# Re-ordering the sync engine's loads in the mix phase and splitting the level-weight load into three gated pieces

A Trainium2 kernel in raw Bass, reviewed for correctness before it was run.

## The reference

~~~python
import math
import jax, jax.numpy as jnp
from jax import lax
import numpy as np
D_MODEL = 1024
BATCH = 1
SEQ = 1024
DEPTH = 1
GRID_W = 64
CTX_LEN = 256
EPS = 1e-6
GLA_HEADS = 4
GLA_DK = D_MODEL // 16
GLA_DV = D_MODEL // 8
GLA_QK = GLA_HEADS * GLA_DK
GLA_V = GLA_HEADS * GLA_DV
GLA_RANK = 16
GLA_TAU = 16.0
GLA_CHUNK = 16
GDN_HEADS = 4
GDN_DK = D_MODEL // 8
GDN_DV = D_MODEL // 8
GDN_QK = GDN_HEADS * GDN_DK
GDN_V = GDN_HEADS * GDN_DV
GDN_CONV_DIM = 2 * GDN_QK + GDN_V
CONV_W = 3
GDN_CHUNK = 64
D_MIX = GLA_V + GDN_V
D_FF = 4 * D_MODEL
PROJ_WIDTHS = (GLA_QK, GLA_QK, GLA_V, GLA_V, GLA_RANK, GDN_CONV_DIM, GDN_V, 2 * GDN_HEADS, 2 * GDN_HEADS)
PROJ_DIM = GLA_QK * 2 + GLA_V * 2 + GLA_RANK + GDN_CONV_DIM + GDN_V + 4 * GDN_HEADS
kernel_name = "hybrid_gla_gdn_prefix_dit"
def rmsnorm(x, g):
    xf = x.astype(jnp.float32)
    y = xf * lax.rsqrt(jnp.mean(xf * xf, axis=-1, keepdims=True) + EPS)
    return (y * g.astype(jnp.float32)).astype(x.dtype)
def l2norm(x):
    return x * lax.rsqrt(jnp.sum(x * x, axis=-1, keepdims=True) + EPS)
def _heads(u, n_heads):
    B, T, _ = u.shape
    return u.reshape(B, T, n_heads, -1).transpose(0, 2, 1, 3)
def short_conv(u, w, rows):
    B, T, C = u.shape
    if rows is not None:
        u = u.reshape(B, rows, GRID_W, C)
    pad = CONV_W // 2
    up = jnp.pad(u, [(0, 0)] * (u.ndim - 2) + [(pad, pad), (0, 0)])
    L = u.shape[-2]
    y = sum(w[i] * up[..., i:i + L, :] for i in range(CONV_W))
    return y.reshape(B, T, C)
def gla_chunked(q, k, v, log_a, S0):
    B, H, T, DK = q.shape
    DV = v.shape[-1]
    C = GLA_CHUNK
    N = T // C
    q = q.reshape(B, H, N, C, DK)
    k = k.reshape(B, H, N, C, DK)
    v = v.reshape(B, H, N, C, DV)
    b = jnp.cumsum(log_a.reshape(B, H, N, C, DK), axis=3)
    b_last = b[:, :, :, -1:, :]
    causal = jnp.tril(jnp.ones((C, C), dtype=bool))[:, :, None]
    diff = b[:, :, :, :, None, :] - b[:, :, :, None, :, :]
    decay = jnp.exp(jnp.where(causal, diff, -jnp.inf))
    scores = jnp.sum(q[:, :, :, :, None, :] * k[:, :, :, None, :, :] * decay, axis=-1)
    intra = jnp.einsum('bhnij,bhnje->bhnie', scores, v)
    dS = jnp.einsum('bhnjd,bhnje->bhnde', k * jnp.exp(b_last - b), v)
    a_chunk = jnp.exp(b_last[:, :, :, 0, :])
    def step(S, inp):
        a_n, dS_n = inp
        return a_n[..., None] * S + dS_n, S
    S_fin, S_prev = lax.scan(step, S0, (jnp.moveaxis(a_chunk, 2, 0), jnp.moveaxis(dS, 2, 0)))
    S_prev = jnp.moveaxis(S_prev, 0, 2)
    inter = jnp.einsum('bhnid,bhnde->bhnie', q * jnp.exp(b), S_prev)
    return (intra + inter).reshape(B, H, T, DV), S_fin
def gdn_chunked(q, k, v, log_alpha, beta, S0):
    B, H, T, DK = q.shape
    DV = v.shape[-1]
    C = GDN_CHUNK
    N = T // C
    q = q.reshape(B, H, N, C, DK)
    k = k.reshape(B, H, N, C, DK)
    v = v.reshape(B, H, N, C, DV)
    beta = beta.reshape(B, H, N, C)
    g = jnp.cumsum(log_alpha.reshape(B, H, N, C), axis=-1)
    g_last = g[..., -1:]
    strict = jnp.tril(jnp.ones((C, C), dtype=bool), -1)
    incl = jnp.tril(jnp.ones((C, C), dtype=bool))
    gdiff = g[..., :, None] - g[..., None, :]
    kk = jnp.einsum('bhnid,bhnjd->bhnij', k, k)
    L = jnp.where(strict, beta[..., :, None] * kk * jnp.exp(jnp.where(strict, gdiff, 0.0)), 0.0)
    A = jnp.eye(C, dtype=L.dtype) + L
    U = lax.linalg.triangular_solve(A, beta[..., None] * v, left_side=True, lower=True, unit_diagonal=True)
    W = lax.linalg.triangular_solve(A, (beta * jnp.exp(g))[..., None] * k, left_side=True, lower=True,
                                    unit_diagonal=True)
    qk = jnp.einsum('bhnid,bhnjd->bhnij', q, k)
    Aqk = jnp.where(incl, qk * jnp.exp(jnp.where(incl, gdiff, 0.0)), 0.0)
    q_dec = q * jnp.exp(g)[..., None]
    k_dec = k * jnp.exp(g_last - g)[..., None]
    a_chunk = jnp.exp(g_last[..., 0])
    def step(S, inp):
        U_n, W_n, Aqk_n, qd_n, kd_n, a_n = inp
        delta = U_n - jnp.einsum('bhcd,bhde->bhce', W_n, S)
        o = jnp.einsum('bhcd,bhde->bhce', qd_n, S) + jnp.einsum('bhij,bhje->bhie', Aqk_n, delta)
        S_new = a_n[..., None, None] * S + jnp.einsum('bhcd,bhce->bhde', kd_n, delta)
        return S_new, o
    xs = tuple(jnp.moveaxis(t, 2, 0) for t in (U, W, Aqk, q_dec, k_dec, a_chunk))
    S_fin, o = lax.scan(step, S0, xs)
    return jnp.moveaxis(o, 0, 2).reshape(B, H, T, DV), S_fin
def prepare_mixers(h, w_in, w_lr, b_lr, conv_w, a_log, dt_bias, rows):
    f32 = jnp.float32
    B, T, _ = h.shape
    p = h @ w_in
    splits = np.cumsum(PROJ_WIDTHS)[:-1].tolist()
    q_a, k_a, v_a, g_a, r_a, qkv_b, g_b, a_b, beta_b = jnp.split(p, splits, axis=-1)
    gla_q = _heads(q_a.astype(f32), GLA_HEADS) * GLA_DK ** -0.5
    gla_k = _heads(k_a.astype(f32), GLA_HEADS)
    gla_v = _heads(v_a.astype(f32), GLA_HEADS)
    lr = jnp.einsum('btr,zrk->zbtk', r_a, w_lr) + b_lr[:, None, None, :]
    gla_log_a = (jax.nn.log_sigmoid(lr.astype(f32)) / GLA_TAU)
    gla_log_a = gla_log_a.reshape(2, B, T, GLA_HEADS, GLA_DK).transpose(0, 1, 3, 2, 4)
    qkv = jax.nn.silu(short_conv(qkv_b, conv_w, rows)).astype(f32)
    q_b, k_b, v_b = jnp.split(qkv, [GDN_QK, 2 * GDN_QK], axis=-1)
    gdn_q = l2norm(_heads(q_b, GDN_HEADS)) * GDN_DK ** -0.5
    gdn_k = l2norm(_heads(k_b, GDN_HEADS))
    gdn_v = _heads(v_b, GDN_HEADS)
    a = a_b.astype(f32).reshape(B, T, 2, GDN_HEADS)
    log_alpha = -jnp.exp(a_log.astype(f32)) * jax.nn.softplus(a + dt_bias.astype(f32))
    gdn_log_alpha = log_alpha.transpose(2, 0, 3, 1)
    gdn_beta = jax.nn.sigmoid(beta_b.astype(f32).reshape(B, T, 2, GDN_HEADS)).transpose(2, 0, 3, 1)
    return dict(gla_q=gla_q, gla_k=gla_k, gla_v=gla_v, gla_log_a=gla_log_a, gla_g=g_a.astype(f32),
                gdn_q=gdn_q, gdn_k=gdn_k, gdn_v=gdn_v, gdn_log_alpha=gdn_log_alpha, gdn_beta=gdn_beta,
                gdn_g=g_b.astype(f32))
def run_mixers(p, init):
    B = p['gla_q'].shape[0]
    if init is None:
        zg = jnp.zeros((B, GLA_HEADS, GLA_DK, GLA_DV), jnp.float32)
        zd = jnp.zeros((B, GDN_HEADS, GDN_DK, GDN_DV), jnp.float32)
        init = (zg, zg, zd, zd)
    o_gla, o_gdn, fin_gla, fin_gdn = 0.0, 0.0, [], []
    for d in range(2):
        f = (lambda u: jnp.flip(u, axis=2)) if d == 1 else (lambda u: u)
        oa, sa = gla_chunked(f(p['gla_q']), f(p['gla_k']), f(p['gla_v']), f(p['gla_log_a'][d]), init[d])
        ob, sb = gdn_chunked(f(p['gdn_q']), f(p['gdn_k']), f(p['gdn_v']), f(p['gdn_log_alpha'][d]),
                             f(p['gdn_beta'][d]), init[2 + d])
        o_gla = o_gla + f(oa)
        o_gdn = o_gdn + f(ob)
        fin_gla.append(sa)
        fin_gdn.append(sb)
    return o_gla, o_gdn, (fin_gla[0], fin_gla[1], fin_gdn[0], fin_gdn[1])
def merge_heads(o_gla, o_gdn, p, gla_norm_g, gdn_norm_g, w_out, dtype):
    B, _, T, _ = o_gla.shape
    ya = rmsnorm(o_gla, gla_norm_g).transpose(0, 2, 1, 3).reshape(B, T, GLA_V) * jax.nn.silu(p['gla_g'])
    yb = rmsnorm(o_gdn, gdn_norm_g).transpose(0, 2, 1, 3).reshape(B, T, GDN_V) * jax.nn.silu(p['gdn_g'])
    return jnp.concatenate([ya, yb], axis=-1).astype(dtype) @ w_out
def sq_relu_mlp(h, w1, w2):
    return jnp.square(jax.nn.relu(h @ w1)) @ w2
def setup_inputs(seed: int = 0) -> dict:
    key = jax.random.key(seed)
    ks = jax.random.split(key, 20)
    f32 = jnp.float32
    def nrm(k, shape, scale):
        return jax.random.normal(k, shape, f32) * scale
    x = nrm(ks[0], (BATCH, SEQ, D_MODEL), 1.0)
    c = nrm(ks[1], (BATCH, D_MODEL), 1.0)
    ctx = nrm(ks[2], (BATCH, CTX_LEN, D_MODEL), 1.0)
    c_ctx = nrm(ks[3], (D_MODEL,), 1.0)
    w_ada = nrm(ks[4], (DEPTH, D_MODEL, 6 * D_MODEL), 0.5 * D_MODEL ** -0.5)
    b_ada = nrm(ks[5], (DEPTH, 6 * D_MODEL), 0.01)
    norm1_g = 1.0 + nrm(ks[6], (DEPTH, D_MODEL), 0.02)
    norm2_g = 1.0 + nrm(ks[7], (DEPTH, D_MODEL), 0.02)
    w_in = nrm(ks[8], (DEPTH, D_MODEL, PROJ_DIM), D_MODEL ** -0.5)
    gla_w_lr = nrm(ks[9], (DEPTH, 2, GLA_RANK, GLA_QK), GLA_RANK ** -0.5)
    gla_b_lr = nrm(ks[10], (DEPTH, 2, GLA_QK), 0.1)
    gdn_conv_w = nrm(ks[11], (DEPTH, CONV_W, GDN_CONV_DIM), CONV_W ** -0.5)
    gdn_a_log = jnp.log(jax.random.uniform(ks[12], (DEPTH, 2, GDN_HEADS), f32, 1.0, 16.0))
    dt = jnp.exp(jax.random.uniform(ks[13], (DEPTH, 2, GDN_HEADS), f32, math.log(1e-3), math.log(1e-1)))
    gdn_dt_bias = dt + jnp.log(-jnp.expm1(-dt))
    gla_norm_g = 1.0 + nrm(ks[14], (DEPTH, GLA_DV), 0.02)
    gdn_norm_g = 1.0 + nrm(ks[15], (DEPTH, GDN_DV), 0.02)
    w_out = nrm(ks[16], (DEPTH, D_MIX, D_MODEL), D_MIX ** -0.5)
    w_ff1 = nrm(ks[17], (DEPTH, D_MODEL, D_FF), D_MODEL ** -0.5)
    w_ff2 = nrm(ks[18], (DEPTH, D_FF, D_MODEL), D_FF ** -0.5)
    final_norm_g = 1.0 + nrm(ks[19], (D_MODEL,), 0.02)
    return {"x": x, "c": c, "ctx": ctx, "c_ctx": c_ctx, "w_ada": w_ada, "b_ada": b_ada,
            "norm1_g": norm1_g, "norm2_g": norm2_g, "w_in": w_in, "gla_w_lr": gla_w_lr,
            "gla_b_lr": gla_b_lr, "gdn_conv_w": gdn_conv_w, "gdn_a_log": gdn_a_log,
            "gdn_dt_bias": gdn_dt_bias, "gla_norm_g": gla_norm_g, "gdn_norm_g": gdn_norm_g,
            "w_out": w_out, "w_ff1": w_ff1, "w_ff2": w_ff2, "final_norm_g": final_norm_g}
def reference(x, c, ctx, c_ctx, w_ada, b_ada, norm1_g, norm2_g, w_in, gla_w_lr, gla_b_lr, gdn_conv_w,
              gdn_a_log, gdn_dt_bias, gla_norm_g, gdn_norm_g, w_out, w_ff1, w_ff2, final_norm_g):
    B, T, _ = x.shape
    rows = T // GRID_W
    xc = ctx
    silu_c = jax.nn.silu(c)
    silu_cc = jax.nn.silu(c_ctx)
    for l in range(DEPTH):
        last = l == DEPTH - 1
        mod_x = (silu_c @ w_ada[l] + b_ada[l])[:, None, :]
        mod_c = silu_cc @ w_ada[l] + b_ada[l]
        sh1x, sc1x, gt1x, sh2x, sc2x, gt2x = jnp.split(mod_x, 6, axis=-1)
        sh1c, sc1c, gt1c, sh2c, sc2c, gt2c = jnp.split(mod_c, 6, axis=-1)
        hx = rmsnorm(x, norm1_g[l]) * (1.0 + sc1x) + sh1x
        hc = rmsnorm(xc, norm1_g[l]) * (1.0 + sc1c) + sh1c
        args = (w_in[l], gla_w_lr[l], gla_b_lr[l], gdn_conv_w[l], gdn_a_log[l], gdn_dt_bias[l])
        p_c = prepare_mixers(hc, *args, None)
        p_x = prepare_mixers(hx, *args, rows)
        oc_gla, oc_gdn, ctx_states = run_mixers(p_c, None)
        ox_gla, ox_gdn, _ = run_mixers(p_x, ctx_states)
        x = x + gt1x * merge_heads(ox_gla, ox_gdn, p_x, gla_norm_g[l], gdn_norm_g[l], w_out[l], x.dtype)
        hx2 = rmsnorm(x, norm2_g[l]) * (1.0 + sc2x) + sh2x
        x = x + gt2x * sq_relu_mlp(hx2, w_ff1[l], w_ff2[l])
        if not last:
            xc = xc + gt1c * merge_heads(oc_gla, oc_gdn, p_c, gla_norm_g[l], gdn_norm_g[l], w_out[l], xc.dtype)
            hc2 = rmsnorm(xc, norm2_g[l]) * (1.0 + sc2c) + sh2c
            xc = xc + gt2c * sq_relu_mlp(hc2, w_ff1[l], w_ff2[l])
    return rmsnorm(x, final_norm_g)
_drawn_inputs = setup_inputs
def setup_inputs(seed=0):
    import zlib
    import numpy as np
    out = dict(_drawn_inputs(seed))
    spreads = {}
    factors = {'ctx': 3.652,
     'c_ctx': 5.712,
     'b_ada': 3.335,
     'norm1_g': 7.681,
     'norm2_g': 19.709,
     'gla_b_lr': 8.0,
     'gla_norm_g': 29.598,
     'gdn_norm_g': 29.979,
     'final_norm_g': 8.16}
    for name, (base, spread) in spreads.items():
        noise = np.random.default_rng([zlib.crc32(name.encode()), seed]).standard_normal(out[name].shape)
        drawn = base * np.exp(spread * noise) if base else spread * noise
        out[name] = __import__('jax').numpy.asarray(drawn.astype(out[name].dtype))
    for name, factor in factors.items():
        out[name] = (out[name] * factor).astype(out[name].dtype)
    return out
~~~

## The kernel before

This version passed the check below.

Parts that the change does not touch are left out, as marked.

~~~python
from contextlib import ExitStack
import numpy as np
import concourse.bass as bass
from concourse import mybir
F32 = mybir.dt.float32
F32R = mybir.dt.float32r
ALU = mybir.AluOpType
ACT = mybir.ActivationFunctionType
AX = mybir.AxisListType
P = 128
D = 1024
KT = D // P
NLAT, NCTX = 1024, 256
NTOK = NLAT + NCTX
TL, TC = NLAT // P, NCTX // P
NT = TL + TC
C = 64
NH = 4
GRID_W = 64
EPS = 1e-6
QK_A, V_A = 256, 512
OFF_QA, OFF_KA, OFF_VA, OFF_GA, OFF_R, OFF_QKV, OFF_GB, OFF_AB = 0, 256, 512, 1024, 1536, 1552, 3088, 3600
RANK = 16
LEVELS = 6
NADA = 6 * D
FF = 4 * D
SCRATCH = "Internal"
GLA_SCALE = (QK_A // NH) ** -0.5
GLA_DECAY = 1.0 / 16.0
GDN_SCALE = P ** -0.5
DEBUG = ()
def pos_of(tile):
    return (tile + TC) % NT
class Alloc:
    def __init__(self, nc, ctx, tag=""):
        self.nc, self.ctx, self.tag, self.sems = nc, ctx, tag, []
    def sb(self, name, shape, dt=F32):
        return self.ctx.enter_context(self.nc.sbuf_tensor(name, shape, dt))
    def ps(self, name, shape, dt=F32):
        return self.ctx.enter_context(self.nc.psum_tensor(name, shape, dt))
    def sem(self, name):
        if not self.sems:
            self.ctx.callback(self.clear_sems)
        self.sems.append(self.nc.alloc_semaphore(name=self.tag + name))
# ... lines 45 to 56 left out
def modulate_phase(nc, A, K, S):
    with ExitStack() as ctx:
        m = Alloc(nc, ctx, "mod_")
        GROUPS = ((0, 2), (2, 2), (4, 2), (6, 1), (7, 1))
        NG = len(GROUPS)
        TOGETHER = ((0, 1), (1, 1), (2, 2), (4, 2), (6, 2), (8, 2))
# ... lines 63 to 93 left out
        HALF = 512
        PIECES = [(0, 0, HALF), (1, 0, HALF), (0, HALF, NTOK), (1, HALF, NTOK), (2, 0, NTOK), (3, 0, NTOK), (4, 0, NTOK),
                  (5, 0, NTOK), (6, 0, NTOK), (7, 0, HALF), (7, HALF, NTOK)]
        BY_ACT = (1, 3, 5, 6)
        T_ACT = 6
        def fulls(x):
            return sum((k in BY_ACT) == (PIECES[x][0] in BY_ACT) for k, _, _ in PIECES[:x + 1])
        def full_piece(eng, op, x, sem):
            k, lo, hi = PIECES[x]
            for v, a, b in ((0, lo, min(hi, NLAT)), (1, max(lo, NLAT), hi)):
                if a < b:
                    last = op(xt[:, k, a:b], sc1[:, k, v:v + 1], K.mod[:, k, v:v + 1])
# ... lines 106 to 146 left out
        def _(act):
# ... lines 148 to 174 left out
            def full(x):
                k, lo, hi = PIECES[x]
                act.wait_ge(sc1_done, [k in range(a, a + n) for a, n in GROUPS].index(True) + 1)
                if hi > HALF:
                    act.wait_ge(t_act, 2 * (NT - T_ACT))
                act.wait_ge(t_dve, 2 * T_ACT)
                full_piece(act, lambda a, s, b: act.activation(a, a, ACT.Identity, scale=s, bias=b), x, hf_act)
            def high(x):
                k, lo, hi = PIECES[x]
                act.wait_ge(hf_act if k in BY_ACT else hf_dve, fulls(x))
                act.activation(K.hhi[:, k, lo:hi], xt[:, k, lo:hi], ACT.Copy).then_inc(hi_done, 1)
            def roots(r):
                t, n = TOGETHER[r]
# ... lines 188 to 223 left out
        def _(dve):
# ... lines 225 to 259 left out
            def full(x):
                k, lo, hi = PIECES[x]
                if hi > HALF:
                    dve.wait_ge(t_act, 2 * (NT - T_ACT))
                dve.wait_ge(t_dve, 2 * T_ACT)
                full_piece(dve, lambda a, s, b: dve.tensor_scalar(a, a, s, b, ALU.mult, ALU.add), x, hf_dve)
            def low(x):
                k, lo, hi = PIECES[x]
                dve.wait_ge(hi_done, x + 1)
                dve.tensor_tensor(K.hlo[:, k, lo:hi], xt[:, k, lo:hi], K.hhi[:, k, lo:hi].bitcast(F32),
                                  ALU.subtract).then_inc(lo_done, 1)
            variance(0)
# ... lines 272 to 375 left out
def project_phase(nc, A, K, S):
    with ExitStack() as ctx:
        m = Alloc(nc, ctx, "proj_")
        W = 256
        UNITS = [("small", 0, 48, 0),
# ... lines 381 to 387 left out
        NU = len(UNITS)
        VA = [un[0] for un in UNITS].index("va")
        LRSEG = (0, 2, 1)
        PW = C + 1
# ... lines 392 to 423 left out
        ss_ready, lnss_done, rs_done, n_done = m.sem("ss_ready"), m.sem("lnss_done"), m.sem("rs_done"), m.sem("n_done")
        tr_ready, tr_out = m.sem("tr_ready"), m.sem("tr_out")
        st_n = [m.sem("st_n0"), m.sem("st_n1")]
        st_tok, st_qk = [m.sem("st_tok0"), m.sem("st_tok1")], m.sem("st_qk")
# ... lines 428 to 435 left out
        SEG = [(0, 512), (512, 512), (1024, 256)]
        LATE0 = 2 * D
        NLATE = (NADA - LATE0) // P
        arow = lr_x[:, :2 * P].rearrange("p (x n) -> p x n", n=P)
        late = [room[:, x:x + KT * P] for x in (0, KT * P, 4 * KT * P)]
        NL = len(late)
# ... lines 442 to 447 left out
        LAST_GATE = NU - 1
# ... lines 449 to 479 left out
        NSTORES = 2 * NT + 4 * TL
        NTR = 3
        TURNS = ((0, 4), (4, 4), (8, 2))
        PART = ((0, 4), (4, 4), (8, 2))
        KIN, QIN = LEVELS, LEVELS + 1
        KINDS = [KIN, QIN] + list(range(LEVELS))
        ITEMS = [(0, kind) for kind in KINDS] + [(2, KIN)] + [(1, kind) for kind in KINDS]
# ... lines 487 to 491 left out
        SUMS_AT = {place(n): i for i, n in enumerate(starts)}
        WEIGH_AT = {place(n + 1): i for i, n in enumerate(starts)}
# ... lines 494 to 504 left out
        def _(sp):
# ... lines 506 to 529 left out
            def store_item(i):
                t0, n, kind, w, _, _ = item(i)
                sp.wait_ge(wt_done, i + 1)
                if kind == KIN:
                    s = pos_of(t0)
                    dst = S["kin"][s:s + n]
                elif kind == QIN:
                    dst = S["qin"][t0:t0 + n]
                else:
                    dst = S["wl"][t0:t0 + n, :, kind]
                w = w.rearrange("p (z t n) -> p z t n", z=2, t=n)
                for z in range(2):
# ... lines 542 to 634 left out
        def _(act):
# ... lines 636 to 646 left out
            def finish_conv(i):
                kind = kinds[i]
                act.wait_ge(conv_done, i + 1)
                if i >= 2:
                    act.wait_ge(n_done, n_norm(i - 1))
                    if n_turn(i - 1):
                        act.wait_ge(tr_ready, NTR * n_turn(i - 1))
                n = NLAT if kind == "q" else NTOK
                table[0] = "silu"
# ... lines 656 to 783 left out
        def _(dve):
# ... lines 785 to 794 left out
            def conv(cn):
# ... lines 796 to 803 left out
                then_step(dve.tensor_scalar(y_sb[:, :n], u_sb[:, :n], w[1], None, ALU.mult))
                for lo, hi, row in ((0, NLAT, GRID_W), (NLAT, NTOK, NCTX)):
                    if lo >= n:
                        continue
                    uu = u_sb[:, lo:hi].rearrange("p (r w) -> p r w", w=row)
                    yy = y_sb[:, lo:hi].rearrange("p (r w) -> p r w", w=row)
                    then_step(dve.scalar_tensor_tensor(yy[:, :, 1:], uu[:, :, :row - 1], w[0], yy[:, :, 1:],
                                                       ALU.mult, ALU.add))
                    last = dve.scalar_tensor_tensor(yy[:, :, :row - 1], uu[:, :, 1:], w[2], yy[:, :, :row - 1],
                                                    ALU.mult, ALU.add)
                    if hi < n:
                        then_step(last)
                last.then_inc(conv_done, 1)
            def norm(cn):
# ... lines 818 to 825 left out
                if 2 <= k < 6:
                    dve.wait_ge(tr_ready, NTR * (k - 1))
                dve.scalar_tensor_tensor(n_sb[:, k % 2, :n], z_sb[:, cn % 2, :n], GDN_SCALE if kind == "q" else 1.0,
                                         sq_sb[:, :n], ALU.mult, ALU.mult).then_inc(n_done, 1)
# ... lines 830 to 834 left out
            def turn_out(cn, groups):
# ... lines 836 to 840 left out
                for r in groups:
                    t0, n = TURNS[r]
                    f = NTR * k + r
                    dve.wait_ge(tr_ready, f + 1)
                    dve.tensor_copy(tok_sb[:, k % 2, t0:t0 + n, :].rearrange("p t n -> p (t n)"),
                                    ps_tr[:, f % 2, :n * P]).then_inc(tr_out, 1)
# ... lines 847 to 960 left out
        def _(pe):
# ... lines 962 to 1010 left out
            def turn(cn, groups):
# ... lines 1012 to 1020 left out
                for r in groups:
# ... lines 1022 to 1025 left out
                    for i in range(n):
                        last = pe.transpose(ps_tr[:, f % 2, i * P:(i + 1) * P], src[:, (t0 + i) * P:(t0 + i + 1) * P],
                                            K.ident[:])
                    last.then_inc(tr_ready, 1)
            for i, (u, kind, j, s) in enumerate(outs):
                b, width = u % 2, UNITS[u][2]
# ... lines 1032 to 1079 left out
def mix_phase(nc, A, K, S):
    LAST = LEVELS - 1
    with ExitStack() as ctx:
# ... lines 1083 to 1100 left out
        gva = m.sb("gva", [P, NH, P])
        wl = m.sb("wl", [P, LEVELS, 2, 2, P])
        kin, kint = m.sb("kin", [P, 2, 2, P]), m.sb("kint", [P, 2, 2, P])
        atg = m.sb("atg", [P, NH, C])
        pd = [m.ps(f"pd{d}", [P, 512]) for d in R2]
# ... lines 1106 to 1114 left out
        ld_rows, ld_eg, ld_kt, ld_vt = m.sem("ld_rows"), m.sem("ld_eg"), m.sem("ld_kt"), m.sem("ld_vt")
        ld_kin, ld_qk, ld_gv, ld_wl = m.sem("ld_kin"), m.sem("ld_qk"), m.sem("ld_gv"), two("ld_wl")
        abs_done, e_done = m.sem("abs_done"), m.sem("e_done")
        bm_done, eb_done, em_done = m.sem("bm_done"), m.sem("eb_done"), m.sem("em_done")
# ... lines 1119 to 1121 left out
        bv_done, kd_done, qd_done = m.sem("bv_done"), m.sem("kd_done"), m.sem("qd_done")
        ks_ready, qs_done, r_done, tr_ready = m.sem("ks_ready"), m.sem("qs_done"), m.sem("r_done"), m.sem("tr_ready")
        dl_done, ds_ready, sta_done, st_done = m.sem("dl_done"), m.sem("ds_ready"), two("sta_done"), two("st_done")
        o_ready, o_out = m.sem("o_ready"), two("o_out")
        sc_ready, acc_step = m.sem("sc_ready"), m.sem("acc_step")
        kt_ready, kt_out, scan_back = m.sem("kt_ready"), m.sem("kt_out"), m.sem("scan_back")
        gs_ready, gs_out, scan = two("gs_ready"), two("gs_out"), m.sem("gla_scan")
        og_ready, og_out = m.sem("og_ready"), m.sem("og_out")
        def after(eng, sem, n):
            if n > 0:
                eng.wait_ge(sem, n)
        def pos(d, s):
            if d == 0:
                return s
            return 11 - s if s >= TC else 1 - s
        def lat(s):
            return s >= TC
        def part(d, n):
            return n if d == 0 else 1 - n
        half = lambda c: slice(c * C, (c + 1) * C)
        head = lambda h: slice(h * P, (h + 1) * P)
        cell = lambda h, z=0: slice(256 * z + h * C, 256 * z + (h + 1) * C)
        bank = lambda b: b[:].rearrange("p (h j) -> p h j", h=NH)
        cells = lambda b, z=0: b[:, 256 * z:256 * (z + 1)].rearrange("p (h j) -> p h j", h=NH)
        def steps(body):
            for it in range(NT + 1):
                body(it if it < NT else None, it - 1 if it else None)
        def view(t, off, dims):
            base = t[:]
            return bass.AP(base.tensor, base.offset + off, [base.ap[0]] + dims)
        block = ctx.enter_context(nc.Block())
        @block.sync
        def _(sp):
            def out_weight(k):
                if k >= 2:
                    sp.wait_ge(wo_scaled, k - 1)
                sp.dma_start(K.wraw[:, k], A["w_out"][k * P:(k + 1) * P]).then_inc(ld_wo[k % 2], 16)
            def keys(s):
                b = s % 2
                after(sp, ks_ready, 2 * (s - 1))
                if lat(s):
                    after(sp, qs_done, 2 * (s - 1 - TC))
                for d in R2:
                    sp.dma_start(kc[b][:, d], S["k"][pos(d, s)]).then_inc(ld_kc[b], 16)
                if lat(s):
                    for d in R2:
                        sp.dma_start(qc[b][:, d], S["q"][pos(d, s)]).then_inc(ld_qc[b], 16)
            def decays(s):
                if s:
                    sp.wait_ge(g0_done[0], s)
                    sp.wait_ge(g0_done[1], s)
                    if lat(s - 1):
                        sp.wait_ge(at_done[0], s - TC)
                        sp.wait_ge(at_done[1], s - TC)
                for kind, dst in ((0, ebc), (1, bbc)):
                    for d in R2:
                        r = d * NT * NH + pos(d, s) * NH
                        for c in R2:
                            sp.dma_start(dst[half(c), part(d, c)],
                                         S["row"][kind, r:r + NH, half(c)].partition_broadcast(C)).then_inc(ld_rows, 16)
            def constants(sem, *pairs):
                for dst, n in pairs:
                    sp.dma_start(dst[:], A[n]).then_inc(sem, 16)
            def query_decays(s):
                after(sp, qd_done, s - TC)
                for d in R2:
                    r = d * NT * NH + pos(d, s) * NH
                    sp.dma_start(egb[:, d], S["row"][2, r:r + NH, :].partition_broadcast(P)).then_inc(ld_eg, 16)
            def values(s):
                after(sp, r_done, 8 * s)
                for n in R2:
                    for d in R2:
                        c = part(d, n)
                        sp.dma_start(vtn[half(c), n], S["vt"][pos(d, s)][half(c)]).then_inc(ld_vt, 16)
            def token_keys(s):
                after(sp, ds_ready, 2 * s)
                for n in R2:
                    for d in R2:
                        c = part(d, n)
                        sp.dma_start(ktn[half(c), n], S["kt"][pos(d, s)][half(c)]).then_inc(ld_kt, 16)
            def linear(s):
                after(sp, kt_ready, s)
                sp.dma_start(kin[:], S["kin"][s]).then_inc(ld_kin, 16)
                if lat(s):
                    n = s - TC
                    after(sp, sc_ready, 2 * n - 1)
                    sp.dma_start(gqk[:], S["gqk"][n]).then_inc(ld_qk, 16)
                    sp.dma_start(wl[:, 0:3], S["wl"][n, :, 0:3]).then_inc(ld_wl[0], 16)
                    after(sp, sc_ready, 2 * n)
                    sp.dma_start(wl[:, 3:6], S["wl"][n, :, 3:6]).then_inc(ld_wl[1], 16)
                after(sp, gs_ready[1], s)
                if lat(s):
                    after(sp, og_ready, s - TC)
                sp.dma_start(gva[:], S["va"][s].rearrange("p (h n) -> p h n", h=NH)).then_inc(ld_gv, 16)
            keys(0)
            decays(0)
            constants(ld_inc, (str_m, "k_str"), (inc_m, "k_inc"))
            constants(ld_lev, (eye, "k_eye"), (lev_m, "k_lev"))
            linear(0)
            values(0)
            token_keys(0)
            constants(ld_sel, (smask, "k_smask"))
            def step(p, r):
                if p is not None:
                    if p + 1 < NT:
                        decays(p + 1)
                    if p:
                        values(p)
                    if p + 1 < NT:
                        keys(p + 1)
                        if lat(p + 1):
                            query_decays(p + 1)
                    if p:
                        token_keys(p)
                    if p + 1 < NT:
                        linear(p + 1)
                    if p == 0:
                        for i, n in enumerate(("gla_norm_g", "gdn_norm_g")):
                            sp.dma_start(ngain[:, i:i + 1], A[n].rearrange("a n -> n a")).then_inc(ld_ngain, 16)
                    if p < KT:
                        out_weight(p)
            steps(step)
        @block.gpsimd
        def _(pool):
            pool.memset(st[:], 0.0).then_inc(init_done, 1)
            def weigh(s):
                pool.wait_ge(ld_rows, 128 * (s + 1))
                if s == 0:
                    pool.wait_ge(ld_inc, 32)
                pool.tensor_tensor(bbc[:], bbc[:], str_m[:].unsqueeze(2).broadcast_to([P, 2, NH, C]),
                                   ALU.mult).then_inc(bm_done, 1)
                pool.wait_ge(bm_done, s + 1)
                pool.wait_ge(e_done, s + 1)
                pool.tensor_tensor(bbc[:], ebc[:], bbc[:], ALU.mult).then_inc(eb_done, 1)
                if lat(s):
                    pool.wait_ge(eb_done, s + 1)
                    pool.tensor_tensor(ebc[:], ebc[:], inc_m[:].unsqueeze(2).broadcast_to([P, 2, NH, C]),
                                       ALU.mult).then_inc(em_done, 1)
            def scale_queries(s):
                pool.wait_ge(kk_ready[0], s + 1)
                pool.wait_ge(kk_ready[1], s + 1)
                pool.wait_ge(ld_eg, 32 * (s - TC + 1))
                pool.tensor_tensor(qc[s % 2][:], qc[s % 2][:], egb[:], ALU.mult).then_inc(qd_done, 1)
            def decay_state(s, n):
                pool.wait_ge(ks_ready, 2 * s + n + 1)
                if lat(s):
                    pool.wait_ge(qs_done, 2 * (s - TC) + n + 1)
                for d in R2:
                    pool.tensor_tensor(st[:, d], st[:, d], aB[:, part(d, n), d, pos(d, s)].unsqueeze(2).broadcast_to([P, NH, P]),
                                       ALU.mult).then_inc(sta_done[d], 1)
            weigh(0)
            def step(p, r):
                if p is not None and lat(p):
                    scale_queries(p)
                if r is not None:
                    decay_state(r, 1)
                if p is not None:
                    if p + 1 < NT:
                        weigh(p + 1)
                    decay_state(p, 0)
            steps(step)
        @block.scalar
        def _(act):
            act.preload_act_table_set("natural_log_exp_and_others")
            def decay(s):
                act.wait_ge(ld_rows, 128 * (s + 1))
                for n in R2:
                    for h in range(NH):
                        last = act.activation(ebc[:, n, h], ebc[:, n, h], ACT.Abs, bias=smn[:, n, s, 3, h:h + 1], scale=-1.0)
                last.then_inc(abs_done, 1)
                act.wait_ge(abs_done, s + 1)
                act.activation(ebc[:], ebc[:], ACT.Exp, scale=-1.0).then_inc(e_done, 1)
            def scale_tokens(s):
                act.wait_ge(ld_vt, 64 * (s + 1))
                for n in R2:
                    for h in range(NH):
                        last = act.activation(vtn[:, n, h], vtn[:, n, h], ACT.Copy, scale=smn[:, n, s, 1, h:h + 1])
                last.then_inc(bv_done, 1)
            def scale_keys(s):
                act.wait_ge(ld_kt, 64 * (s + 1))
                for n in R2:
# ... lines 1303 to 1309 left out
            def delta(s, n):
                act.wait_ge(tr_ready, 2 * s + n + 1)
                act.activation(dl[n][:], bank(pr[1]), ACT.Copy).then_inc(dl_done, 1)
            def outputs(s):
# ... lines 1314 to 1317 left out
            def keys_out(s):
                act.wait_ge(kt_ready, s + 1)
                for c in R2:
                    after(act, gs_ready[c], s)
                act.activation(kint[:].rearrange("p z a n -> p (z a n)"), pg[:, 1], ACT.Copy).then_inc(kt_out, 1)
            def states_out(s, c):
# ... lines 1324 to 1336 left out
            def step(p, r):
# ... lines 1338 to 1343 left out
                if p is not None:
# ... lines 1345 to 1349 left out
                    keep_turned(p, 4)
                if r is not None and lat(r):
                    outputs(r)
                if p is not None:
# ... lines 1354 to 1356 left out
                    for c in R2:
                        states_out(p, c)
                    if lat(p):
                        linear_out(p)
            steps(step)
        @block.vector
        def _(dve):
            def system(s):
                dve.wait_ge(eb_done, s + 1)
                for b in R2:
                    dve.wait_ge(kk_ready[b], s + 1)
                    dve.tensor_tensor(gt[:, b], cells(pd[b]), bbc[:, b], ALU.mult).then_inc(g0_done[b], 1)
                    if lat(s):
                        dve.wait_ge(em_done, s - TC + 1)
                        dve.tensor_tensor(att[s % 2][:, b], cells(pd[b], 1), ebc[:, b], ALU.mult).then_inc(at_done[b], 1)
# ... lines 1372 to 1400 left out
            def state(s, n):
                dve.wait_ge(ds_ready, 2 * s + n + 1)
                for d in R2:
                    dve.wait_ge(sta_done[d], 2 * s + n + 1)
# ... lines 1405 to 1411 left out
            def accumulate(s, g):
                to = atg[:].rearrange("p (a x) j -> p x a j", x=2)
                dve.wait_ge(sc_ready, 2 * (s - TC) + g + 1)
                if s == TC and g == 0:
                    dve.wait_ge(ld_sel, 16)
                if g == 0:
                    after(dve, og_ready, s - TC)
                for e in range(4 if g == 0 else 3):
                    got = pg[:, :, e * P:(e + 1) * P].rearrange("p x (a j) -> p x a j", a=2)
# ... lines 1421 to 1451 left out
            def step(p, r):
# ... lines 1453 to 1465 left out
                if p is not None:
                    factor(p, 3)
                    if lat(p):
                        accumulate(p, 0)
                    factor(p, 4)
                if r is not None and lat(r):
                    outputs(r)
                if p is not None:
                    residual(p, 0)
                    factor(p, 5)
                    if lat(p):
                        accumulate(p, 1)
                    inverse(p)
# ... lines 1479 to 1487 left out
        def _(pe):
# ... lines 1489 to 1494 left out
            def system(s):
                k, q = kc[s % 2], qc[s % 2]
                pe.wait_ge(ld_kc[s % 2], 32 * (s // 2 + 1))
                if lat(s):
                    pe.wait_ge(ld_qc[s % 2], 32 * ((s - TC) // 2 + 1))
                for b in R2:
                    after(pe, tt_done[b], s)
                    for h in range(NH):
                        for c in R2:
                            d = part(b, c)
                            last = pe.matmul(pd[b][half(c), cell(h)], k[:, d, h, half(c)], k[:, d, h, half(c)], start=True, stop=True)
                    if lat(s):
                        for h in range(NH):
                            for c in R2:
# ... lines 1509 to 1512 left out
            def turn_system(s):
                if s == 0:
                    pe.wait_ge(ld_lev, 32)
                for b in R2:
                    pe.wait_ge(g0_done[b], s + 1)
                    if lat(s):
                        pe.wait_ge(at_done[b], s - TC + 1)
                    for h in range(NH):
# ... lines 1521 to 1539 left out
            def predict(s, n):
                for d in R2:
                    after(pe, st_done[d], 2 * s + n)
                for h in range(NH):
                    for d in R2:
                        c = part(d, n)
                        last = pe.matmul(pr[0][half(c), head(h)], kc[s % 2][:, d, h, half(c)], st[:, d, h], start=True, stop=True)
                last.then_inc(ks_ready, 1)
            def query(s, n):
                pe.wait_ge(qd_done, s - TC + 1)
                if s == TC and n == 0:
                    pe.wait_ge(row_out, 2)
                for d in R2:
                    after(pe, o_out[d], s - TC)
                for h in range(NH):
                    for d in R2:
                        c = part(d, n)
                        last = pe.matmul(po[d][half(c), head(h)], qc[s % 2][:, d, h, half(c)], st[:, d, h], start=(h == 0),
                                         stop=False, skip_group_check=True)
                last.then_inc(qs_done, 1)
            def solve(s, n):
                if n == 0:
                    for d in R2:
                        pe.wait_ge(tt_done[d], s + 1)
                for h in range(NH):
                    pe.wait_ge(r_done, 8 * s + 4 * n + h + 1)
                    for d in R2:
                        c = part(d, n)
                        last = pe.matmul(pr[1][half(c), head(h)], tt[half(c), n, h], rr[half(c), h], start=True, stop=True)
                last.then_inc(tr_ready, 1)
            def update(s, n):
                pe.wait_ge(dl_done, 2 * s + n + 1)
                pe.wait_ge(kd_done, s + 1)
                for h in range(NH):
                    for d in R2:
                        c = part(d, n)
                        last = pe.matmul(pr[d][:, head(h)], ktn[half(c), n, h], dl[n][half(c), h], start=True, stop=True)
                last.then_inc(ds_ready, 1)
            def answer(s, n):
                for h in range(NH):
                    for d in R2:
                        c = part(d, n)
                        last = pe.matmul(po[d][half(c), head(h)], att[s % 2][half(c), n, h], dl[n][half(c), h], start=False,
                                         stop=True, skip_group_check=True)
                if n == 1:
                    last.then_inc(o_ready, 1)
            def turn_keys(s):
                pe.wait_ge(ld_kin, 16 * (s + 1))
                after(pe, gs_out[0], s)
                if lat(s):
                    pe.wait_ge(acc_step, 7 * (s - TC) + 4)
                for z in R2:
                    for a in R2:
                        last = pe.transpose(pg[:, 1, head(2 * z + a)], kin[:, z, a], K.ident[:])
                last.then_inc(kt_ready, 1)
            def scores(s, g):
                if g == 0:
                    pe.wait_ge(ld_qk, 16 * (s - TC + 1))
                    after(pe, og_out, s - TC)
                    for c in R2:
                        pe.wait_ge(gs_out[c], s)
                else:
                    pe.wait_ge(acc_step, 7 * (s - TC) + 4)
                    pe.wait_ge(kt_out, s + 1)
                pe.wait_ge(ld_wl[g], 16 * (s - TC + 1))
                for e in range(4 if g == 0 else 3):
                    for a in R2:
                        for c in R2:
                            for x in R2:
                                r = half(x)
                                if g == 0 and e == 0:
                                    kk, qq = gqk[r, 1, a, half(c)], gqk[r, 0, a, half(c)]
                                else:
                                    w = e - 1 if g == 0 else 3 + e
                                    kk, qq = wl[r, w, 1, a, half(c)], wl[r, w, 0, a, half(c)]
                                last = pe.matmul(pg[half(c), x, e * P + a * C:e * P + (a + 1) * C], kk, qq, start=True, stop=True)
                last.then_inc(sc_ready, 1)
            def states(s):
                pe.wait_ge(kt_out, s + 1)
                pe.wait_ge(ld_gv, 16 * (s + 1))
                if lat(s):
                    pe.wait_ge(acc_step, 7 * (s - TC + 1))
                for z in R2:
                    for hd in range(NH):
                        a, x = hd // 2, hd % 2
                        for c in R2:
                            last = pe.matmul(pg[half(x), 1 - c, head(2 * z + a)], kint[half(c), z, a, half(x)], gva[half(c), hd],
                                             start=True, stop=True)
                            if z == 1 and hd == NH - 1:
                                last.then_inc(gs_ready[c], 1)
            def linear(s):
                pe.wait_ge(acc_step, 7 * (s - TC + 1))
                pe.wait_ge(gs_out[0], s + 1)
                for hd in range(NH):
                    for c in R2:
                        last = pe.matmul(pg[half(c), 1, head(hd)], atg[half(c), hd], gva[half(c), hd], start=True, stop=True)
                last.then_inc(og_ready, 1)
            def keep_busy(s, n):
                if s == 0:
                    pe.wait_ge(row_out, 2)
                for _ in range(n):
                    pe.matmul(po[1][:, :P], K.ident[:], K.ident[:], start=True, stop=True)
            def step(p, r):
                if r is not None:
                    solve(r, 0)
                if p is not None:
                    system(p)
                if r is not None:
                    update(r, 0)
                    if lat(r):
                        answer(r, 0)
                if p is not None:
                    turn_system(p)
                    if p <= TC:
                        keep_busy(p, 4)
                if r is not None:
                    predict(r, 1)
                if p is not None:
                    level(p, 0)
                    if p <= TC:
                        keep_busy(p, 6)
                if r is not None:
                    if lat(r):
                        query(r, 1)
                    solve(r, 1)
# ... lines 1665 to 1668 left out
                if r is not None:
                    update(r, 1)
                    if lat(r):
                        answer(r, 1)
                if p is not None:
                    level(p, 2)
                    if lat(p):
                        scores(p, 0)
                    if p <= TC:
# ... lines 1678 to 1685 left out
                    turn_keys(p)
                    if lat(p):
                        scores(p, 1)
                    level(p, 5)
                    if lat(p):
                        query(p, 0)
                    states(p)
                    if lat(p):
                        linear(p)
            steps(step)
            for _ in range(8):
                pe.matmul(pd[0][:, :P], K.ident[:], K.ident[:], start=True, stop=True)
def merge_phase(nc, A, K, S):
    with ExitStack() as ctx:
# ... lines 1700 to 1846 left out
        def _(dve):
# ... lines 1848 to 1871 left out
            def low(t):
                for i in range(2):
                    dve.wait_ge(hi_done, 2 * t + i + 1)
                    hi = yhi[:, t % 2, 4 * i:4 * i + 4].rearrange("p k n -> p (k n)")
                    dve.tensor_tensor(ylo[:, t % 2, 4 * i:4 * i + 4].rearrange("p k n -> p (k n)"), ps_t[:, i], hi.bitcast(F32),
                                      ALU.subtract).then_inc(lo_done, 1)
            def advance(to, done):
# ... lines 1879 to 1994 left out
def mlp_phase(nc, A, K, S, out):
    PAIRS = FF // (2 * P)
    GP = 4
    NG = PAIRS // GP
    LOOK = 5
# ... lines 2000 to 2006 left out
    START = 12
    x_order = [M6, M5, M3, M4]
    O1, O2, O6, O7, O5, O4, O3 = range(7)
    NS = 7 * NG
# ... lines 2011 to 2013 left out
    with ExitStack() as ctx:
# ... lines 2015 to 2066 left out
        ld_gain, w_gated, z_done, gss_done, gsum_done, gvar_done, gln_done, grstd_done, y_done = sems(
            "ld_gain w_gated z_done gss_done gsum_done gvar_done gln_done grstd_done y_done")
        def after(eng, sem, n):
            if n > 0:
                eng.wait_ge(sem, n)
# ... lines 2072 to 2096 left out
        FINAL = [4, 5, 6, 7, 0, 1, 2, 3]
# ... lines 2098 to 2196 left out
        def _(act):
# ... lines 2198 to 2226 left out
            def high_w1(n):
# ... lines 2228 to 2230 left out
                act.wait_ge(ld_w1[p % 2], 16 * (p // 2 + 1))
                after(act, w_sum, sums_before(n))
                act.activation(w1r_hi[:, i], weight(n), ACT.Copy).then_inc(w_hi, 1)
            def high_a(n):
# ... lines 2235 to 2259 left out
            def take_out(n):
                p, i = hidden[n]
                if i == M1:
                    act.wait_ge(prod, n + 1)
                    after(act, c11_done, p)
                    act.activation(s12[:, 0], qbank(p), ACT.Copy).then_inc(s1_done, 1)
                elif i == M6:
                    act.wait_ge(prod, n + 1)
                    after(act, c21_done, p)
                    act.activation(s12[:, 1], qbank(p), ACT.Copy).then_inc(s2_done, 1)
                elif i == M5:
                    act.wait_ge(prod, n + 1)
                    after(act, c22_done, p)
                    if p == 0:
                        act.wait_ge(x_lo, 4)
# ... lines 2275 to 2396 left out
        def _(dve):
# ... lines 2398 to 2468 left out
            def take_out(n):
                p, i = hidden[n]
                if i == M2:
# ... lines 2472 to 2475 left out
                    else:
                        after(dve, st_h[p % 2], 7 * 16 * (p // 2))
                    dve.tensor_tensor(hb[:, p % 2, 0], s12[:, 0], mbank(p), ALU.add).then_inc(c11_done, 1)
                elif i == M5:
# ... lines 2480 to 2629 left out
        def _(pe):
# ... lines 2631 to 2645 left out
            for n, (p, i) in enumerate(hidden):
# ... lines 2647 to 2656 left out
                if i == M1:
                    after(pe, c12_done, p - 1)
                    to = qbank(p)
                elif i == M6:
# ... lines 2661 to 2668 left out
                elif i == M2:
                    after(pe, c11_done, p - 1)
                    to = mbank(p)
                elif i == M7:
                    after(pe, c21_done, p - 1)
                    to = rbank(p)
                else:
# ... lines 2676 to 2730 left out
def hybrid_block(nc, A, out):
    dram = {"k": [NT, P, NH, P], "q": [NT, P, NH, P], "kt": [NT, P, NH, P], "vt": [NT, P, NH, P],
            "gqk": [TL, P, 2, 2, P], "kin": [NT, P, 2, 2, P], "wl": [TL, P, LEVELS, 2, 2, P], "va": [NT, P, V_A],
            "gate": [TL, P, 2 * V_A], "qin": [TL, P, 2, 2, P], "row": [3, 2 * NT * NH, P],
            "x1": [TL, P, D], "hid": [7, FF // (2 * P), P, 512]}
    S = {n: nc.dram_tensor("s_" + n, s, F32, kind=SCRATCH).ap() for n, s in dram.items()}
    K = Kept()
    with ExitStack() as ctx:
        m = Alloc(nc, ctx)
        K.stored = ctx.enter_context(nc.semaphore("stored"))
# ... lines 2741 to 2760 left out
        K.x1_done = ctx.enter_context(nc.semaphore("x1_done"))
        K.x1_saved = [ctx.enter_context(nc.semaphore(f"x1_saved{h}")) for h in range(3)]
# ... lines 2763 to 2773 left out
def kernel(**inputs):
# ... lines 2775 to 2783 left out
    A = {n: nc.dram_tensor("in_" + n, a.shape, F32, kind="ExternalInput").ap() for n, a in arrays.items()}
    out = nc.dram_tensor("out", (NLAT, D), F32, kind="ExternalOutput").ap()
# ... lines 2786 to 2791 left out
~~~

## The change

The sync queue of the mix phase used to fetch the next step's level weights `wl` in two large loads at the end of the previous step. The new version fetches them inside the step that uses them, as levels 0-2, 3 and 4-5. Each piece is released by a TensorE milestone (`tr_ready`, `ds_ready`), so that the transfers are spread out and do not delay the decays, values and token keys on the critical path. The output-weight and token-key loads move earlier in the step, the next step's keys wait until the first scores are done, and TensorE's wait for the second weight group counts two loads per step.

~~~diff
--- before.py
+++ after.py
@@ -1198,49 +1198,60 @@
                 for n in R2:
                     for d in R2:
                         c = part(d, n)
                         sp.dma_start(ktn[half(c), n], S["kt"][pos(d, s)][half(c)]).then_inc(ld_kt, 16)
+            def weights(s, lo, hi):
+                n = s - TC
+                after(sp, sc_ready, 2 * n - (1 if hi <= 3 else 0))
+                sp.dma_start(wl[:, lo:hi], S["wl"][n, :, lo:hi]).then_inc(ld_wl[0 if hi <= 3 else 1], 16)
             def linear(s):
-                after(sp, kt_ready, s)
-                sp.dma_start(kin[:], S["kin"][s]).then_inc(ld_kin, 16)
                 if lat(s):
                     n = s - TC
                     after(sp, sc_ready, 2 * n - 1)
                     sp.dma_start(gqk[:], S["gqk"][n]).then_inc(ld_qk, 16)
-                    sp.dma_start(wl[:, 0:3], S["wl"][n, :, 0:3]).then_inc(ld_wl[0], 16)
-                    after(sp, sc_ready, 2 * n)
-                    sp.dma_start(wl[:, 3:6], S["wl"][n, :, 3:6]).then_inc(ld_wl[1], 16)
+                after(sp, kt_ready, s)
+                sp.dma_start(kin[:], S["kin"][s]).then_inc(ld_kin, 16)
                 after(sp, gs_ready[1], s)
                 if lat(s):
                     after(sp, og_ready, s - TC)
                 sp.dma_start(gva[:], S["va"][s].rearrange("p (h n) -> p h n", h=NH)).then_inc(ld_gv, 16)
+            decays(0)
             keys(0)
-            decays(0)
             constants(ld_inc, (str_m, "k_str"), (inc_m, "k_inc"))
             constants(ld_lev, (eye, "k_eye"), (lev_m, "k_lev"))
             linear(0)
             values(0)
             token_keys(0)
             constants(ld_sel, (smask, "k_smask"))
             def step(p, r):
                 if p is not None:
+                    if lat(p):
+                        sp.wait_ge(tr_ready, 2 * r + 1)
+                        weights(p, 0, 3)
                     if p + 1 < NT:
                         decays(p + 1)
+                    if lat(p):
+                        sp.wait_ge(ds_ready, 2 * r + 1)
+                        weights(p, 3, 4)
                     if p:
                         values(p)
+                    if p < KT:
+                        out_weight(p)
+                    if lat(p):
+                        sp.wait_ge(tr_ready, 2 * r + 2)
+                        weights(p, 4, 6)
+                    if p:
+                        token_keys(p)
                     if p + 1 < NT:
+                        if lat(p):
+                            sp.wait_ge(sc_ready, 2 * (p - TC) + 1)
                         keys(p + 1)
                         if lat(p + 1):
                             query_decays(p + 1)
-                    if p:
-                        token_keys(p)
-                    if p + 1 < NT:
                         linear(p + 1)
                     if p == 0:
                         for i, n in enumerate(("gla_norm_g", "gdn_norm_g")):
                             sp.dma_start(ngain[:, i:i + 1], A[n].rearrange("a n -> n a")).then_inc(ld_ngain, 16)
-                    if p < KT:
-                        out_weight(p)
             steps(step)
         @block.gpsimd
         def _(pool):
             pool.memset(st[:], 0.0).then_inc(init_done, 1)
@@ -1600,9 +1611,9 @@
                         pe.wait_ge(gs_out[c], s)
                 else:
                     pe.wait_ge(acc_step, 7 * (s - TC) + 4)
                     pe.wait_ge(kt_out, s + 1)
-                pe.wait_ge(ld_wl[g], 16 * (s - TC + 1))
+                pe.wait_ge(ld_wl[g], (16, 32)[g] * (s - TC + 1))
                 for e in range(4 if g == 0 else 3):
                     for a in R2:
                         for c in R2:
                             for x in R2:
~~~

## The check

The check is the build for the chip, then a run in the instruction-level simulator with its race detector on. The run must end, and the outputs must be finite and agree with the reference within bounds. The ways it can end:

A. it passes
B. a data race: two accesses to the same memory (SBUF, PSUM or DRAM) that nothing orders, a PSUM bank conflict among them
C. a semaphore race: a wait that different increments can meet, or an increment or clear that is not ordered with a wait and can change what the wait sees
D. deadlock or hang: instructions wait on each other for ever, whether the build finds the cycle, the simulator stops, or the run times out
E. NaN or inf turns up in an output or on the way
F. wrong values: finite, but they differ from the reference by more than the check allows
G. a read of memory that was never written or still holds another tile's data, or an access out of bounds
H. the build refuses the kernel: no space, an operand or instruction that the hardware rules do not allow, or a check of the builder such as low-precision accumulation
I. the chip stops the program with an error

## The review, before the run

Only the order of `sp`'s DMAs, the split of the load of levels 3-5 in two, a few added `sp` waits and one TensorE wait change. The main risks are therefore a cycle through the in-order sync queue, a miscounted load semaphore, and a buffer overwritten too early.

**Count on `ld_wl`.**
- `weights(p, 0, 3)` adds 16 to `ld_wl[0]`. `weights(p, 3, 4)` and `weights(p, 4, 6)` each add 16 to `ld_wl[1]`.
- The waits are `(16, 32)[g] * (s - TC + 1)`. For s=2 they are 16 and 32, and for s=9 they are 128 and 256. The loads of steps 2 to 9 give exactly those totals.
- Two DMAs in flight share `ld_wl[1]`, but the wait asks for the full sum. The next pair is held by `sc_ready >= 2n`, which follows that wait. No partial count can satisfy it.

**Reuse of `wl`.** `scores(s, 0)` reads levels 0-2 (`w = e - 1`) and `scores(s, 1)` reads 3-5 (`w = 3 + e`). Levels 0-2 are overwritten after `sc_ready >= 2n-1`, and the other two pieces after `2n`. These are the completions of the previous step's two score groups. The slices are disjoint.

**Reuse of the other buffers.**
- `gqk` is reloaded after `sc_ready >= 2n-1`, and its only reader shown is e=0 of group 0. Moving it ahead of the `kt_ready` wait is safe.
- `kin` and `gva` keep `kt_ready`, `gs_ready[1]` and `og_ready`.
- `keys(p+1)` still waits `ks_ready >= 2p` and `qs_done >= 2(p-TC)`, so both predictions and both queries of step p-1 have left that parity.
- `values`, `token_keys`, `decays` and `query_decays` keep their own guards.
- Swapping `decays(0)` with `keys(0)` changes nothing in ordering, since neither waits at s=0.

**Deadlock, step p with r = p-1.** TensorE runs `solve(r,0)`, `system(p)`, `update(r,0)`, `predict(r,1)`, `solve(r,1)`, `update(r,1)`, `scores(p,0)`, `turn_keys(p)`, `scores(p,1)`, `states(p)`, `linear(p)`. The sync queue meets these waits in order:
- `tr_ready >= 2r+1` is `solve(r,0)`, which uses data from step r. At p=2 the value is 3, and solves (0,0), (0,1), (1,0) supply it.
- `decays(p+1)` needs `g0_done` and `at_done` of `system(p)`. That needs keys and rows from step p-1 and no `wl`.
- `ds_ready >= 2r+1` is `update(r,0)`. It is already implied by the `r_done >= 8p` that `values(p)` waits for through `predict(r,1)`.
- `tr_ready >= 2r+2` is `solve(r,1)`, which is implied by the `ds_ready >= 2p` of `token_keys(p)`.
- `sc_ready >= 2(p-TC)+1` is `scores(p,0)`. It needs `gqk` from `linear(p)` in step p-1 and `ld_wl[0]`, issued at the head of this step. Nothing before it in TensorE or Pool needs `keys(p+1)` or `query_decays(p+1)`, which are first used in step p+1.
- `linear(p+1)` waits for `turn_keys(p)`, `states(p)` and, if latent, `linear(p)`. `turn_keys(p)` comes before `scores(p,1)` on TensorE, `states(p)` and `linear(p)` after it. Those need `scores(p,1)`, whose two loads precede `token_keys(p)` in the queue.

Step 9 skips the next-step loads, and the drain step issues nothing.

**Least trusted place.** `out_weight(p)` now sits before `weights(p, 4, 6)` and waits `wo_scaled >= p-1`, so weight p-2 must already be scaled. The scaling code is not shown. If VectorE scaled weight p-2 only after `accumulate(p, 1)` of the same step, step 2 would close a cycle through `scores(2,1)`. If weight r is scaled in step r+1, weight p-2 is finished in step p-1 and the wait is harmless. The load-then-scale-one-step-later shape and the two alternating `ld_wo` semaphores fit the second reading. The `ngain` load is still issued in step 0 with no wait on scaling before it, so scaling weight 0 is not blocked.

**Shapes and numerics.** A one-level slice is `[P,1,2,2,P]` on both sides. The arithmetic is untouched.

Chances: A 0.85, B 0.03, C 0.02, D 0.07, E 0.005, F 0.01, G 0.01, H 0.005, I 0.00.

Forecast: A.

## The result

The version passed the check. It also gave the right result on a Trainium2 chip.

## Which parts matter

Each of these was run through the same check:

- the change without its part at lines 1209 to 1211 (from `sp.dma_start(wl[:, 0:3], S["wl"][n, :, 0:3]).then_inc(ld_wl[0], 16)`) of the kernel before: deadlocked ("DeadlockException: Deadlock detected! / simulate(): machine quiescent with 30 timeline(s) still parked — deadlock: /   core 0 I-5328: parked on SemWait { wait: SyncWait { sync_type: semaphore, id: 171, ant_name: Some("mix_gs_ready1"), wait_mode: sem_ge_imm, wait_value: Some(1), wait_reg: None }, receive_overhead_ns: 0 }")
- the change without its part at lines 1226 to 1231 (from `if p + 1 < NT:`) of the kernel before: deadlocked ("DeadlockException: Deadlock detected! / simulate(): machine quiescent with 22 timeline(s) still parked — deadlock: /   core 0 I-5362: parked on SemWait { wait: SyncWait { sync_type: semaphore, id: 135, ant_name: Some("mix_g0_done0"), wait_mode: sem_ge_imm, wait_value: Some(3), wait_reg: None }, receive_overhead_ns: 0 }")

## Why

The change moves loads along one in-order sync queue, so the real risk is a cycle. It passed the check and gave the right result on the chip. The lines below explain why.

**The `wl` counts.** Per latent step, `weights(p, 0, 3)` adds 16 to `ld_wl[0]`, and the other two pieces add 32 to `ld_wl[1]`. TensorE waits for `(16, 32)[g] * (s - TC + 1)`: 16 and 32 at step 2, 128 and 256 at step 9. Keeping 16 for group 1 would have let `scores(2, 1)` start with only one of its two pieces counted (not run). The Trainium skill's page "DMA: Bandwidth & Descriptors" warns that two DMAs in flight on one semaphore can satisfy a partial count early. Here the wait asks for the full sum. The next pair is held by `after(sp, sc_ready, 2 * n - (1 if hi <= 3 else 0))` until the scores that waited for the previous pair are complete.

**Overwriting `wl`.** The same `after` keeps levels 0-2 until the previous step's first score group is done, and levels 3-5 until its second is done. TensorE also issues both groups of step p-1 before `solve(r, 0)`, whose `tr_ready` releases the first load of step p.

**No cycle on the sync queue.** In code order, TensorE in step p has `solve(r, 0)`, `update(r, 0)`, `solve(r, 1)`, `update(r, 1)`, `scores(p, 0)`, `turn_keys(p)`, `scores(p, 1)`, `states(p)`. The sync queue waits for the first three, issues one `wl` piece after each, then waits for `update(r, 1)` in `token_keys(p)`, then for `scores(p, 0)`, then for `turn_keys(p)` and `states(p)` in `linear(p + 1)`. Every load that a TensorE item needs precedes the wait on that item. Putting `weights(p, 4, 6)` after `linear(p + 1)` would have closed a cycle. The queue would wait for `gs_ready[1]` from `states(p)`, which in code order follows `scores(p, 1)`, which would wait for that load (not run).

**The runs with a part left out.** Both deadlock, and both fit loads that vanish rather than loads in a wrong order.
- Without the part at 1209 to 1211, the old `wl` lines stay, and the re-added `kin` load that replaces them goes too. The first `kin` load is already removed, so nothing loads `kin`. The old `wl` lines sit under `if lat(s)` and are not reached in `linear(0)` or `linear(1)`. In code order, TensorE's `turn_keys(0)` waits for `ld_kin` and precedes `states(0)`. The queue's `linear(1)` waits for `gs_ready[1]` at 1, which only `states(0)` can give. That matches the message "mix_gs_ready1" with "wait_value: Some(1)".
- Without the part at 1226 to 1231, the insertions in `step` vanish: every call of `weights`, `out_weight`, and `token_keys(p)` after step 0, since their old places are removed. The message shows "mix_g0_done0" with "wait_value: Some(3)", the value `decays(3)` and `turn_system(2)` wait for. The first missing load whose wait is printed above is token keys for step 1: `scale_keys(1)` waits for `ld_kt` at 128. `wl` is first needed at `scores(2, 0)`, after `turn_system(2)` in code order, so its loss alone does not explain the stop.

**Not settled.** The path from the missing loads to `g0_done` runs through lines left out. Whether the missing token keys or output weights stopped it first is open. No run removes a single new wait, so none shows that the `tr_ready`, `ds_ready` or `sc_ready` gates in `step` are needed for correctness. Their effect on time is not shown.

## On a chip

The chip run gave the right result too, so the pass was borne out there; this rests on the stated result alone. Whether spreading the loads makes the kernel faster, and whether every run lands the same way, is shown by nothing above.

## The review in hindsight

The forecast was right. The deciding step was the walk along the sync queue against TensorE's order, ending with "Those need `scores(p,1)`, whose two loads precede `token_keys(p)` in the queue." That rules out the cycle through the new `wl` loads. The `ld_wl` arithmetic closed the risk of a miscounted semaphore.

Its least trusted place, `out_weight(p)` ahead of `weights(p, 4, 6)`, was left open because the scaling code is not shown. It gave the right condition for a cycle there, and the pass shows the cycle does not arise. The argument from the two alternating `ld_wo` semaphores was only suggestive, and the review marked it so.

Its statement that `kin` keeps its guard holds for the whole change. The first run with a part left out drops the re-added `kin` load, and that variant deadlocks.

## What to carry to other kernels

When loads move along an engine's in-order instruction queue, list each load and confirm that it is still issued as often as its consumer's wait counts; both runs with a part left out dropped loads and deadlocked. Read the parked semaphore and its value to find the trip, then trace what the producer of that semaphore is itself waiting for. When one load is split into several on one semaphore, the consumer must wait for the full sum, because the skill's DMA page says a partial count does not tell which bytes have landed; check too that no later load on that semaphore can be in flight before the counted loads have landed.
